# A change to a kernel

A Trainium2 kernel in raw Bass. Each change is traced through the code before it is run; then its result is given, and at the end why.

## The inputs

From the reference program:

~~~python
D_MODEL = 1024
BATCH = 1
SEQ = 512
DEPTH = 2
DEC_BATCH = 8
DEC_SEQ = 4
PAST_LEN = 1024
PAGE_SIZE = 128
N_A_LAYERS = DEPTH // 2
N_B_LAYERS = DEPTH - N_A_LAYERS
CHUNK = 128
A_WIDTH = 3 * D_MODEL // 4
A_GROUPS = 4
A_GROUP_DIM = A_WIDTH // A_GROUPS
MEM_TOKENS = 256
MEM_HEADS = 4
MEM_HEAD_DIM = 64
MEM_WIDTH = MEM_HEADS * MEM_HEAD_DIM
HEAD_DIM = 64
NSA_HEADS = A_WIDTH // HEAD_DIM
NSA_KV_HEADS = 4
GQA_GROUP = NSA_HEADS // NSA_KV_HEADS
NSA_WIDTH = NSA_HEADS * HEAD_DIM
KV_WIDTH = NSA_KV_HEADS * HEAD_DIM
N_BRANCH = 3
CMP_BLOCK = 32
CMP_STRIDE = 16
CMP_RATIO = CMP_BLOCK // CMP_STRIDE
CMP_HIDDEN = 2 * HEAD_DIM
SEL_BLOCK = 64
SEL_TOPK = 16
WINDOW = 512
SEL_Q_BLOCK = 32
ROPE_THETA = 500000.0
ROPE_DIM = HEAD_DIM // 4
D_FF = 4 * D_MODEL
DEEPNORM_ALPHA = (2.0 * DEPTH) ** 0.25
DEEPNORM_BETA = (8.0 * DEPTH) ** -0.25
LN_EPS = 1e-5
NEG = -1e30
FORCE_BONUS = 1e4
kernel_name = "yoco_gmlp_nsa_memory_decoder_step"
~~~

The reference program's inputs, by name, type and shape:

~~~text
x_prompt: float32 [1, 512, 1024]
x_sample: float32 [8, 4, 1024]
cache_cmp_kv: float32 [80, 128, 2, 4, 64]
cache_slc_kv: float32 [80, 128, 2, 4, 64]
cache_win_kv: float32 [8, 512, 2, 4, 64]
cache_mem_kv: float32 [2, 8, 256, 2, 4, 64]
page_table: int32 [8, 8]
mem_prompt: float32 [1, 256, 1024]
w_in_a: float32 [1, 1024, 1792]
ln_v_g: float32 [1, 768]
ln_v_b: float32 [1, 768]
w_spatial: float32 [1, 4, 128, 128]
b_spatial: float32 [1, 4, 128]
w_out_a: float32 [1, 1024, 1024]
w_in_b: float32 [1, 1024, 1060]
w_out_b: float32 [1, 1024, 1024]
w_kv_shared: float32 [1024, 1536]
cmp_pe: float32 [32, 2, 64]
w_phi1: float32 [32, 2, 64, 128]
w_phi2: float32 [2, 128, 64]
w_mem_kv: float32 [2, 1024, 512]
ln1_g: float32 [2, 1024]
ln1_b: float32 [2, 1024]
ln2_g: float32 [2, 1024]
ln2_b: float32 [2, 1024]
w_up: float32 [2, 1024, 4096]
w_down: float32 [2, 4096, 1024]
~~~

## The kernel

This version passes the check below. Parts that the changes do not touch are left out, as marked.

~~~python
from contextlib import ExitStack
import numpy as np
import concourse.bass as bass
from concourse import mybir
F32 = mybir.dt.float32
F32R = mybir.dt.float32r
I32 = mybir.dt.int32
ACT = mybir.ActivationFunctionType
ALU = mybir.AluOpType
AX = mybir.AxisListType.X
P = 128
D = 1024
KD = D // P
SEQ, NB, DEC = 512, 8, 4
SAMP = NB * DEC
TOK = SEQ + SAMP
HALF = TOK // 2
NQT = SEQ // P
NT = NQT + 1
AW = 768
KA = AW // P
HD = 64
NH, NG, GQ = 12, 4, 3
FF = 4096
# ... lines 25 to 40 left out
SLOT = 2048
# ... lines 42 to 74 left out
def weight_slots(w):
# ... lines 76 to 82 left out
    def down(m, half, tile):
        rows = m[half * FF // 2:(half + 1) * FF // 2, tile * P:(tile + 1) * P]
# ... lines 85 to 99 left out
IN_B = [(0, 256), (256, 256), (512, 256), (768, 146), (914, 146)]
W_MEM, W_INA, W_OUTA, W_MLP0, W_KV, W_INB, W_OUTB, W_MLP1 = 0, 4, 11, 15, 47, 53, 58, 62
N_SLOTS = 94
T_MEM, T_INA, T_OUTA, T_MLP0 = 0, 8, 22, 30
T_KV = T_MLP0 + 2 * (16 + 8)
T_INB = T_KV + 30
T_OUTB = T_INB + 25
T_MLP1 = T_OUTB + 8
def build(nc, w, o, scratch):
    with ExitStack() as ctx:
# ... lines 110 to 118 left out
        def sem(name):
            return ctx.enter_context(nc.semaphore(name))
        ps = ctx.enter_context(nc.psum_tensor("ps", [P, 8, 512], F32))
        cst = sb("cst", [P, NCONST])
        resid = sb("resid", [P, KD, TOK])
        XPAD = KD * TOK + 96
        x_hi = sb("x_hi", [P, XPAD], F32R)
        x_lo = sb("x_lo", [P, XPAD], F32R)
        w_raw = sb("w_raw", [P, 2, SLOT])
# ... lines 128 to 137 left out
        mean = sb("mean", [P, TOK])
# ... lines 139 to 168 left out
        q_mem = [sb(f"q_mem{i}", [P, NB * P], F32, at=addr[x] + 4 * KA * TOK) for i, x in enumerate(("x_hi", "x_lo"))]
# ... lines 170 to 176 left out
        def x3(t):
            return t[:, 0:KD * TOK].rearrange("p (k t) -> p k t", k=KD)
        ident = cst[:, C_ID:C_ID + P]
        ones = cst[:, C_ONE:C_ONE + P]
        def region(t, at, *shape, parts=P):
            n = int(np.prod(shape))
            v = t[0:parts, at:at + n]
            names = "abcd"[:len(shape)]
            if len(shape) == 1:
                return v
            return v.rearrange(f"p ({' '.join(names)}) -> p {' '.join(names)}",
                               **{x: s for x, s in zip(names[:-1], shape[:-1])})
# ... lines 189 to 192 left out
        split_ready = sem("split_ready")
        tile_done = sem("tile_done")
        read_act = sem("read_act")
# ... lines 196 to 219 left out
        def out_of(t):
            n = sum(x == dve_reads[t] for x in dve_reads[:t + 1])
            return (read_dve if dve_reads[t] else read_act), n
        def load_slot(sp, s, lots):
            for parts, ks, src in lots:
                n = src.shape[-1]
                dst = w_raw[parts, s % 2, 0:slot_k(s) * n].rearrange("p (k c) -> p k c", c=n)
# ... lines 227 to 253 left out
        def feature_tile(pe, par, bank, c0, nk, width, src_hi, src_lo, late=None):
# ... lines 255 to 281 left out
        def pe_token_slot(pe, s, t0, n_tok_tiles, a_hi, a_lo, width):
            pe.wait_ge(split_ready, s + 1)
            wv_hi = w_hi[:, s % 2, 0:KD * width].rearrange("p (k c) -> p k c", c=width)
            wv_lo = w_lo[:, s % 2, 0:KD * width].rearrange("p (k c) -> p k c", c=width)
            for j in range(n_tok_tiles):
                t = t0 + j
                if t >= 2:
                    pe.wait_ge(*out_of(t - 2))
                terms = []
                for k in range(KD):
                    terms += split_terms(a_hi(k, j), a_lo(k, j), wv_hi[:, k, :], wv_lo[:, k, :])
                product(ps[:, 2 * (t % 2), 0:width], terms, tile_done)
# ... lines 294 to 303 left out
        ln_hi = sem("ln_hi")
        ln_lo = sem("ln_lo")
# ... lines 306 to 320 left out
        def pool_sums(pool, src, par, ready, ready_at, ln, step, cols=slice(0, TOK)):
            pool.wait_ge(ready, ready_at)
            pool.wait_ge(sum1_done, sums_at(ln) + step)
            nc.gpsimd.tensor_tensor(sum1[:, cols], sum1[:, cols], src, ALU.add).then_inc(sum1_done, 1)
            pool.wait_ge(sq_ready, sum(LN_STEPS[:ln]) + step + 1)
            pool.wait_ge(sum2_done, sums_at(ln) + step)
            nc.gpsimd.tensor_tensor(sum2[:, cols], sum2[:, cols], sq[:, par, cols], ALU.add).then_inc(sum2_done, 1)
# ... lines 328 to 367 left out
        def half_no(j, half):
            return 16 * j + KD * half
# ... lines 370 to 379 left out
        def half_tile(pe, par, bank, c0, nk, width, src_hi, src_lo, half, midway=None):
# ... lines 381 to 391 left out
        def pe_tail(pe, j):
            tiles, per = tail_tiles(j), TAIL[j] // 2
            last = [W_OUTA + 2, W_MLP0 + 30, W_OUTB + 2, W_MLP1 + 30][j]
            if per == 2:
                nk, width, src_hi, src_lo = KD, 256, xk(x_hi), xk(x_lo)
            else:
                nk, width, src_hi, src_lo = 16, P, lambda k: h_hi[:, k, :], lambda k: h_lo[:, k, :]
            for i, (t, m) in enumerate(tiles):
                if i % per == 0:
                    pe.wait_ge(split_ready, last + i // per + 1)
                if i < 2:
                    pe.wait_ge(*out_of(t - 2))
                half_tile(pe, (last + i // per) % 2, tail_bank(j, i, 0), P * (i % per), nk, width, src_hi, src_lo,
                          0).then_inc(tail_done, 1)
            for i, (t, m) in enumerate(tiles):
# ... lines 407 to 411 left out
                half_tile(pe, (last + i // per) % 2, tail_bank(j, i, 1), P * (i % per), nk, width, src_hi, src_lo, 1,
                          midway).then_inc(tile_done, 1)
# ... lines 414 to 423 left out
        def tail_add(dve, j, i, half):
            t, m = tail_tiles(j)[i]
            r, out = resid[:, m, cols_of(half)], ps[:, tail_bank(j, i, half), 0:HALF]
            if half:
                dve.wait_ge(tile_done, t + 1)
# ... lines 429 to 437 left out
        def act_norm(act, j, half, m):
            cols = cols_of(half)
            act.wait_ge(scaled, KA + half_no(j, half) + m + 1)
            nc.scalar.activation(x_tile(x_hi, m)[:, cols] if j < 3 else resid[:, m, cols], resid[:, m, cols], ACT.Identity,
                                 bias=lnp[:, 16 * j + 8 + m:16 * j + 9 + m]).then_inc(ln_hi, 1)
        def act_tail(act, j):
# ... lines 444 to 466 left out
            if j < 3:
                for m in range(KD):
                    act.wait_ge(ln_lo, half_no(j, 1) + m + 1)
                    r = resid[:, m, cols_of(1)]
                    nc.scalar.activation(r, r, ACT.Identity, bias=lnp[:, 16 * j + 8 + m:16 * j + 9 + m]).then_inc(ln_whole, 1)
        def pool_tail(pool, j):
# ... lines 473 to 475 left out
            for half in range(2):
                pool.wait_ge(mean_ready, stat_no(j, half))
                for m in range(KD):
                    r = resid[:, m, cols_of(half)]
                    nc.gpsimd.tensor_tensor(r, r, mean[:, cols_of(half)], ALU.subtract).then_inc(centred, 1)
# ... lines 481 to 483 left out
            if j < 3:
                for m in range(KD):
                    pool.wait_ge(ln_lo, half_no(j, 0) + m + 1)
                    r = resid[:, m, cols_of(0)]
                    nc.gpsimd.tensor_scalar(r, r, lnp[:, 16 * j + 8 + m:16 * j + 9 + m], None, ALU.add).then_inc(ln_whole, 1)
        def dve_norm(dve, j, half, between=None):
            cols = cols_of(half)
            for m in range(KD + 2):
                if m == 4 and between is not None:
                    between()
                if m < KD:
                    r = resid[:, m, cols]
                    dve.wait_ge(centred, KA + half_no(j, half) + m + 1)
                    nc.vector.scalar_tensor_tensor(out=r, in0=r, scalar=lnp[:, 16 * j + m:16 * j + m + 1],
                                                   in1=rstd[:, cols], op0=ALU.mult, op1=ALU.mult).then_inc(scaled, 1)
                if m >= 2 and j < 3:
                    n = m - 2
                    dve.wait_ge(ln_hi, half_no(j, half) + n + 1)
                    nc.vector.scalar_tensor_tensor(out=x_tile(x_lo, n)[:, cols], in0=resid[:, n, cols],
                                                   scalar=lnp[:, 16 * j + 8 + n:16 * j + 9 + n],
                                                   in1=x_tile(x_hi, n)[:, cols].bitcast(F32), op0=ALU.add,
                                                   op1=ALU.subtract).then_inc(ln_lo, 1)
# ... lines 506 to 527 left out
        MLP_W, MLP_T = (W_MLP0, W_MLP1), (T_MLP0, T_MLP1)
# ... lines 529 to 535 left out
        def pe_mlp(pe, l):
            for h in range(2):
                s0, t0 = MLP_W[l] + 16 * h, MLP_T[l] + 24 * h
                up_read, down_read = out_of(t0)[1], out_of(t0 + 16)[1]
                def up(i, first, last):
# ... lines 541 to 543 left out
                    for e in range(2):
                        pe.wait_ge(split_ready, s0 + e + 1 + 2 * i)
                        for n in range(2):
                            pe.wait_ge(read_act, up_read + 2 * e + n - 2 + 4 * i)
                            feature_tile(pe, (s0 + e) % 2, 2 * ((t0 + n) % 2), P * n, KD, 256, xk(x_hi), xk(x_lo))
                def down(i, first, last):
# ... lines 550 to 552 left out
                    for e in range(2):
                        pe.wait_ge(split_ready, s0 + 8 + e + 1 + 2 * i)
                        pe.wait_ge(read_dve, down_read + e - 2 + 2 * i)
                        if first and e == 1:
                            pe.wait_ge(*out_of(t0 + 15))
# ... lines 558 to 560 left out
                def first_slots():
                    def normed(half, midway=None):
                        par = s0 % 2
                        wv_hi, wv_lo = (x[:, par, :].rearrange("p (k c) -> p k c", c=256) for x in (w_hi, w_lo))
                        for k in range(KD):
                            if midway is not None and k == 4:
                                midway()
                            pe.wait_ge(ln_lo, half_no(2 * l, half) + k + 1)
                            for n in range(2):
# ... lines 570 to 575 left out
                                if half == 1 and k == KD - 1:
                                    mm.then_inc(tile_done, 1)
                    pe.wait_ge(split_ready, s0 + 1)
                    normed(0, lambda: pe_ln_half(pe, 2 * l, 1))
                    pe.wait_ge(split_ready, s0 + 2)
# ... lines 581 to 583 left out
                    for n in range(2):
                        half_tile(pe, (s0 + 1) % 2, 5 + 2 * ((t0 + n) % 2), P * n, KD, 256, xk(x_hi), xk(x_lo),
                                  1).then_inc(tile_done, 1)
                pe.wait_ge(*out_of(t0 - 1))
                each(pe, 4, up, False, h == 0)
                pe.wait_ge(*out_of(t0 + 14))
                pe.wait_ge(h_lo_ready, 32 * l + 16 * h + 13)
                each(pe, 4, down, h == 1, True)
        def act_mlp(act, l):
            for h in range(2):
                s0, t0, q0 = MLP_W[l] + 16 * h, MLP_T[l] + 24 * h, 32 * l + 16 * h
# ... lines 595 to 597 left out
                def up(i, first, last):
                    for e in range(2):
                        if not (first and e == 0):
                            split(i, e, 0, t0 + 2 * e + 4 * i)
                        for n in range(2):
                            t, q = t0 + 2 * e + n, q0 + 2 * e + n
                            act.wait_ge(tile_done, t + 1 + 4 * i)
                            act.wait_ge(sq_h_ready, max(q - 1, 0) + 4 * i)
                            bank = 2 * (t % 2) + (4 if first and e == 1 else 0)
                            nc.scalar.activation(halves(tmp[:, n, :]), ps[:, bank:bank + 2, 0:HALF],
                                                 ACT.Relu).then_inc(read_act, 1)
                            act.wait_ge(read_act, out_of(t)[1] + 4 * i)
                            nc.scalar.activation(h_hi[:, bass.ds(4 * i + 2 * e + n, 1), :], tmp[:, n:n + 1, :],
                                                 ACT.Square).then_inc(h_hi_ready, 1)
                def down(i, first, last):
                    for e in range(2):
                        if not (last and e == 1):
                            split(i, e, 8, t0 + 16 + e + 2 * i)
                        if last:
                            continue
                        if h == 1:
                            t = t0 + 16 + e
                            act_square(act, resid[:, bass.ds(2 * i + e, 1), :], e, read_dve, out_of(t)[1] + 2 * i,
# ... lines 621 to 623 left out
        def dve_mlp(dve, l):
            for h in range(2):
                s0, t0, q0 = MLP_W[l] + 16 * h, MLP_T[l] + 24 * h, 32 * l + 16 * h
# ... lines 627 to 637 left out
                def down(i, first, last):
                    for e in range(2):
# ... lines 640 to 643 left out
                        t = t0 + 16 + e
                        dve.wait_ge(tile_done, t + 1 + 2 * i)
                        r = resid[:, bass.ds(2 * i + e, 1), :].rearrange("p a (h t) -> p (a h) t", h=2)
                        if h == 0:
                            dve.wait_ge(ln_whole, 16 * (2 * l + 1))
                            nc.vector.scalar_tensor_tensor(out=r, in0=r, scalar=ALPHA, in1=pair(t), op0=ALU.mult,
                                                           op1=ALU.add).then_inc(read_dve, 1)
                        else:
                            nc.vector.tensor_tensor(r, r, pair(t), ALU.add).then_inc(read_dve, 1)
                each(dve, 4, up, False, h == 0)
                each(dve, 4, down, h == 1)
        def pool_mlp(pool, l):
            pool_clear_sums(pool, 2 * l + 2)
            for h in range(2):
                t0, q0 = MLP_T[l] + 24 * h, 32 * l + 16 * h
                def up(i, first, last):
                    for e in range(2):
                        for n in range(2):
                            t, q = t0 + 2 * e + n, q0 + 2 * e + n
                            pool.wait_ge(read_act, out_of(t)[1] + 4 * i)
# ... lines 664 to 666 left out
                def down(i, first, last):
                    if last:
                        return
                    for e in range(2):
                        pool_sums(pool, resid[:, bass.ds(2 * i + e, 1), :].rearrange("p a t -> p (a t)"), e,
                                  read_dve, out_of(t0 + 16 + e)[1] + 2 * i, 2 * l + 2, 2 * i + e)
                each(pool, 4, up, False)
                if h == 1:
                    each(pool, 4, down, True)
        def sp_mlp(sp, l):
            m_up, m_down = w["w_up"][l].rearrange("(k p) n -> p k n", p=P), w["w_down"][l]
            for h in range(2):
                s0 = MLP_W[l] + 16 * h
                def up(i, first, last):
                    for e in range(2):
                        s = s0 + e
                        sp.wait_ge(split_ready, s - 1 + 2 * i)
                        dst = w_raw[:, s % 2, :].rearrange("p (k c) -> p k c", c=256)
                        sp.dma_start(dst, m_up[:, :, bass.ds(h * FF // 2 + 256 * e + 512 * i, 256)]).then_inc(raw_in[s % 2], 16)
                def down(i, first, last):
                    for e in range(2):
                        s = s0 + 8 + e
                        sp.wait_ge(split_ready, s - 1 + 2 * i)
                        dst = w_raw[:, s % 2, :].rearrange("p (k c) -> p k c", c=P)
                        rows = m_down[h * FF // 2:(h + 1) * FF // 2, bass.ds(P * e + 2 * P * i, P)]
                        sp.dma_start(dst, rows.rearrange("(k p) n -> p k n", p=P)).then_inc(raw_in[s % 2], 16)
                each(sp, 4, up, False)
                each(sp, 4, down, False)
        def sp_slots(sp, s0, n):
# ... lines 696 to 702 stand in the diff
        more_consts_in = sem("more_consts_in")
        half_in = sem("half_in")
        phi1_in = sem("phi1_in")
        phi1_b_in = sem("phi1_b_in")
        cmp_in = [sem("cmp_in_even"), sem("cmp_in_odd")]
        rows_ready = sem("rows_ready")
        turned = sem("turned")
        turned_act = sem("turned_act")
        turned_dve = sem("turned_dve")
        params_turned = sem("params_turned")
        params_read = sem("params_read")
        hidden = sem("hidden")
        gelued = sem("gelued")
        blocks = sem("blocks")
        blocks_read = sem("blocks_read")
        phi_hi_ready = sem("phi_hi_ready")
        phi_ready = [sem("phi_ready_keys"), sem("phi_ready_values")]
        cmp_raw = [xalt, walt]
        gel = region(arena, 16384, 2, 512)
        pe_row = region(small_rows, 3 * P, P, parts=1)
        phi1_values_in = sem("phi1_values_in")
        pe_rows = region(small_rows, 0, P, parts=32)
        ln_rows = region(small_rows, P, P, parts=76)
        pe_cols = region(small_rows, 2 * P, 32)
        def phi_tiles(t):
            return t[:, :].rearrange("p (l c n) -> p l c n", c=2, n=P)
# ... lines 729 to 731 left out
        def load_phi1(eng, dst, done):
            for e in range(2):
                src = w["w_phi1"].rearrange("(l e) c d n -> e d l c n", e=2)[e]
                for c in range(2):
                    eng.dma_start(dst[HD * e:HD * e + HD, :, c, :], src[:, :, c, :]).then_inc(done, 16)
# ... lines 737 to 775 left out
        def pool_stage0(pool):
            pool.wait_ge(rows_ready, 1)
            for h, done in enumerate((half_in, cmp_in[0])):
# ... lines 779 to 793 left out
        def pe_turn_group(pe, raw, n, n_str, first_wait):
            c, s = n // 8 % 2, n % 8
            at = raw[0:n_str, 0:STRIDE * ROW].rearrange("p (s e x) -> p s e x", s=8, e=2)
# ... lines 797 to 868 left out
        def pe_compress_hidden(pe, q, src, wts, n0, n_seq, n_str):
            for c in range(2):
# ... lines 871 to 876 left out
                for s in range(8):
                    nc.tensor.matmul(out, wts[:, s, c, :], src[:, c, s, :], start=s == 0, stop=False,
                                     skip_group_check=True)
                for s in range(8):
                    nxt = src[:, c, s, :].rearrange("p (a n) -> p a n", n=n_str)[:, :, 1:n_str]
                    mm = nc.tensor.matmul(out1, wts[:, 8 + s, c, :], nxt, start=False, stop=s == 7,
                                          skip_group_check=True)
                mm.then_inc(hidden, 1)
        def act_compress_gelu(act, q, dst, cols, cs=(0, 1)):
# ... lines 886 to 947 left out
        def act_stage0(act):
            def phi(c):
                act.wait_ge(phi1_values_in if c else phi1_in, 32)
                nc.scalar.activation(phi_tiles(phi_hi)[:, :, c, :], phi_tiles(phi_raw)[:, :, c, :], ACT.Copy).then_inc(phi_hi_ready, 1)
# ... lines 952 to 967 left out
        def dve_stage0(dve):
            def phi(c):
                dve.wait_ge(phi_hi_ready, c + 1)
                lo, raw, hi = (phi_tiles(t)[:, :, c, :] for t in (phi_lo, phi_raw, phi_hi))
                nc.vector.tensor_tensor(lo, raw, hi.bitcast(F32), ALU.subtract).then_inc(phi_ready[c], 1)
# ... lines 973 to 986 left out
            nc.vector.tensor_scalar(rows_c[:, 1:4], pages_c[:, 1:4], float(PAGE // STRIDE), cst[:, C_K8:C_K8 + 1],
                                    ALU.mult, ALU.add).then_inc(rows_ready, 1)
# ... lines 989 to 1004 left out
            for q in range(1, 5):
                if q == 4:
                    dve.wait_ge(more_consts_in, 16)
                    dve.wait_ge(pages_in, 16 * (3 + NB))
                    nc.vector.tensor_scalar(rows_s[:, :], pages_s[:, :], float(PAGE // 8), cst[:, C_K16:C_K16 + 1],
                                            ALU.mult, ALU.add).then_inc(rows_ready, 1)
# ... lines 1011 to 1033 left out
        def pool_stage1(pool):
            pool.wait_ge(turned, 48)
            pool.dma_start(x_rows[:, 0:4, :], w["x_prompt"][0].rearrange("(j p) d -> p j d", p=P)).then_inc(rows_in, 16)
            pool.dma_start(x_rows[0:SAMP, 4, :], w["x_sample"].rearrange("b t d -> (b t) d")).then_inc(rows_in, 16)
# ... lines 1038 to 1060 left out
        def act_stage1(act):
            for n in range(10, 14):
                act.wait_ge(x_turned, n + 1)
                k = 4 * (n % 2)
                nc.scalar.activation(m_hi[:, k:k + 4, (n - 10) // 2 * P:((n - 10) // 2 + 1) * P],
                                     ps[:, 4 + n % 4, :].rearrange("p (k m) -> p k m", k=4), ACT.Copy).then_inc(mem_hi_ready, 1)
            for s in range(W_MEM, W_MEM + 4):
# ... lines 1068 to 1071 left out
                if s in (W_MEM + 1, W_MEM + 2):
                    k = s - W_MEM - 1
                    nc.scalar.activation(x3(x_hi)[:, 4 * k:4 * k + 4, :], resid[:, 4 * k:4 * k + 4, :],
                                         ACT.Copy).then_inc(x_hi_ready, 1)
                for j in range(2):
                    t = 2 * s + j
                    act.wait_ge(tile_done, t + 1)
                    nc.scalar.activation(mkv[:, s // 2, j, 256 * (s % 2):256 * (s % 2) + 256],
                                         ps[:, 2 * (t % 2), 0:256], ACT.Copy).then_inc(read_act, 1)
            meet(act, 1)
        def dve_stage1(dve):
# ... lines 1083 to 1098 left out
            nc.vector.memset(x_lo[:, KD * TOK:XPAD].bitcast(F32), 0.0).then_inc(operands_ready, 1)
# ... lines 1100 to 1128 left out
        def pe_att(pe, att, sm, before=no_prep):
            duos = att["duos"]
            for k in range(len(duos) + VALUE_LAG):
# ... lines 1132 to 1153 left out
                if 0 <= v < len(duos) and duos[v]["block"] is None:
# ... lines 1155 to 1164 left out
                    for c in range(chunks):
                        for e in range(2):
                            mm = nc.tensor.matmul(ps[HD * e:HD * e + HD, u["out"] % 2, cols], u["v"](c, e), pt_place(att, u, e)[:, c, :],
                                                  start=u["opens"] and c == 0, stop=u["last"] and c == chunks - 1,
                                                  skip_group_check=True)
                    mm.then_inc(sm["summed"], 1)
        def att_copy(eng, e, att, sm, v):
# ... lines 1172 to 1175 left out
            dst = att["ptc"][u["block"]][:, e, :, :] if u["block"] is not None else \
# ... lines 1177 to 1331 left out
        def act_mem_key(act, M, sm, b):
# ... lines 1333 to 1335 left out
            nc.scalar.activation(M["kt"][:, b % 2, :, :], ps[:, M["key_bank"] + b % 2, :].rearrange("p (t m) -> p t m", t=2),
                                 ACT.Copy).then_inc(sm["kt_ready"], 1)
# ... lines 1338 to 1341 left out
        def act_mem_sums(act, M, sm):
            act.wait_ge(sm["summed"], M["past"]["summed"] + 1)
            nc.scalar.activation(M["sums"][:, 0:8 * P].rearrange("p (b c) -> p b c", b=2), ps[0:8, 0:2, :],
                                 ACT.Copy).then_inc(sm["exp_done"], 1)
        def dve_mem_queries(dve, M, sm):
            dve.wait_ge(sm["q_ready"], M["past"]["q_ready"] + 1)
            for h in range(NG):
                e, tt = h % 2, h // 2
                dst = strided(M["q"][tt][HD * e:HD * e + HD, 0, 4 * h:4 * h + 1], (P + 16, NB), (1, DEC))
# ... lines 1351 to 1431 left out
        def pool_stage2(pool):
# ... lines 1433 to 1438 left out
            pool.wait_ge(*out_of(7))
# ... lines 1440 to 1450 left out
            for m in range(KA):
                nc.gpsimd.tensor_tensor(v_t[:, m, :], v_t[:, m, :], mean[:, :], ALU.subtract).then_inc(centred, 1)
# ... lines 1453 to 1458 left out
        def pe_stage2(pe):
# ... lines 1460 to 1472 left out
            pe.wait_ge(*out_of(T_OUTA - 1))
# ... lines 1474 to 1516 left out
        def act_stage2(act):
            for s in range(W_INA, W_INA + 7):
                act_split(act, s + 1)
                for n in range(2):
                    t = T_INA + 2 * (s - W_INA) + n
                    x = t - T_INA
                    act.wait_ge(tile_done, t + 1)
                    dst = (u_t[:, x, :] if x < KA else v_t[:, x - KA, :] if x < 2 * KA else qm_a[:, x - 2 * KA, :])
                    nc.scalar.activation(halves(dst), pair(t), ACT.Gelu_apprx_tanh if x < 2 * KA else ACT.Copy).then_inc(read_act, 1)
# ... lines 1526 to 1537 left out
            for n in range(KA):
                act.wait_ge(gated, n + 1)
                nc.scalar.activation(x_tile(x_hi, n), u_t[:, n, :], ACT.Copy).then_inc(gated_hi, 1)
# ... lines 1541 to 1544 left out
        def dve_stage2(dve):
# ... lines 1546 to 1557 left out
            dve.wait_ge(*out_of(T_OUTA - 1))
# ... lines 1559 to 1569 left out
            for n in range(10):
# ... lines 1571 to 1573 left out
                width = 512 if part == 0 else AW - 512
                nc.vector.tensor_copy(v_rows[0:m, j, 512 * part:512 * part + width],
                                      ps[0:m, 4 + n % 4, 0:width]).then_inc(vt_read, 1)
# ... lines 1577 to 1607 left out
        def sp_stage2(sp):
            sp.wait_ge(tile_done, tiles_through(W_OUTA - 1))
# ... lines 1610 to 1612 left out
            sp.dma_start(o["gmlp_v"][0].rearrange("b t c -> (b t) c"), v_rows[0:SAMP, 4, :]).then_inc(v_out, 16)
# ... lines 1614 to 1616 left out
        def act_out(act, l):
            s0, t0 = (W_OUTA, T_OUTA) if l == 0 else (W_OUTB, T_OUTB)
# ... lines 1619 to 1625 left out
        def dve_out(dve, l):
            s0, t0 = (W_OUTA, T_OUTA) if l == 0 else (W_OUTB, T_OUTB)
            for s in range(s0, s0 + 2):
                dve_split(dve, s + 1)
                for n in range(2):
                    m = 2 * (s - s0) + n
                    dve.wait_ge(tile_done, t0 + m + 1)
                    if l:
                        dve.wait_ge(ln_whole, 16 * 2)
                    nc.vector.scalar_tensor_tensor(out=halves(resid[:, m, :]), in0=halves(resid[:, m, :]), scalar=ALPHA,
                                                   in1=pair(t0 + m), op0=ALU.mult, op1=ALU.add).then_inc(read_dve, 1)
            dve_split(dve, s0 + 3)
            dve_tail(dve, 2 * l)
        def pool_out(pool, l):
            t0 = T_OUTA if l == 0 else T_OUTB
# ... lines 1641 to 1652 left out
        q_rows = region(arena, 0, 5, AW)
        k_rows = region(arena, 3840, 2, 5, 256)
        v_bank = region(arena, 6400, 5, 2, 256)
        gm = region(arena, 8960, 5, 292)
# ... lines 1657 to 1660 left out
        def q_place(head):
            g, r = divmod(head, GQ)
            return (g // 2 * GQ + r) * 2 + g % 2
        Q_RUNS = [[(0, 3), (3, 1)], [(4, 2), (6, 2)], [(8, 1), (9, 3)]]
        def x_tok(t):
            return lambda k, j: t[:, k * TOK + j * P:k * TOK + (j + 1) * P]
        def rope(dve, v, pitch, heads):
# ... lines 1668 to 1677 left out
            nc.vector.tensor_tensor(b, t[2], t[3], ALU.add).then_inc(roped, 1)
# ... lines 1679 to 1681 left out
        def turn_list():
            def key_groups(br, buf):
                gr = [[(k_rows[:, buf, j, pr * P:(pr + 1) * P], P, j * P) for j in range(NQT)] for pr in range(2)]
                return gr + [[(k_rows[0:SAMP, buf, NQT, pr * P:(pr + 1) * P], SAMP, pr * SAMP) for pr in range(2)]]
            q = [[(q_rows[:, j, x * P:(x + 1) * P], P, j * P) for j in range(NQT)] for x in range(KA)]
            q += [[(q_rows[0:SAMP, NQT, x * P:(x + 1) * P], SAMP, x * SAMP) for x in range(KA)]]
            m = [[(gm[:, j, 36 + tt * P:36 + (tt + 1) * P], P, j * P) for j in range(NQT)] for tt in range(2)]
            m += [[(gm[0:SAMP, NQT, 36 + tt * P:36 + (tt + 1) * P], SAMP, tt * SAMP) for tt in range(2)]]
# ... lines 1690 to 1693 left out
        def pe_turn(pe, x):
            for i, group in enumerate(TURNS[x]):
# ... lines 1696 to 1701 left out
        def act_turned(act, x, dsts):
            for i, (dst, cols) in enumerate(dsts):
# ... lines 1704 to 1706 left out
                if len(dst.shape) == 3:
                    src = src.rearrange("p (a t) -> p a t", t=SAMP)
                nc.scalar.activation(dst, src, ACT.Copy).then_inc(heads_read, 1)
        def key_dsts(br):
            return [(k_t[:, br - 1, pr, 0:SEQ], SEQ) for pr in range(2)] + [(k_t[:, br - 1, :, SEQ:TOK], 2 * SAMP)]
# ... lines 1712 to 1714 left out
        def pe_kv_first(pe):
            def place(p):
                return ps[:, kv_bank(p), 0:256]
            def terms_of(c, j, k):
                wv_hi, wv_lo = (x[:, (W_KV + c) % 2, :].rearrange("p (k c) -> p k c", c=256) for x in (w_hi, w_lo))
                return split_terms(x_tok(x_hi)(k, j), x_tok(x_lo)(k, j), wv_hi[:, k, :], wv_lo[:, k, :])
            def normed(p0, half, midway=None):
                for k in range(KD):
                    if midway is not None and k == 4:
                        midway()
                    pe.wait_ge(ln_lo, half_no(1, half) + k + 1)
                    for p in (p0, p0 + 1):
                        for x, (lhsT, rhs) in enumerate(terms_of(*KV_FIRST[p], k)):
                            mm = nc.tensor.matmul(place(p), lhsT, rhs, start=k == 0 and x == 0, stop=k == KD - 1 and x == 2)
                        if k == KD - 1:
                            mm.then_inc(tile_done, 1)
            def plain(p):
                if p >= 4:
                    pe.wait_ge(*out_of(T_KV + p - 4))
                product(place(p), [y for k in range(KD) for y in terms_of(*KV_FIRST[p], k)], tile_done)
            pe.wait_ge(*out_of(T_KV - 1))
            pe.wait_ge(split_ready, W_KV + 1)
            normed(0, 0, lambda: pe_ln_half(pe, 1, 1))
            pe.wait_ge(split_ready, W_KV + 2)
            plain(2)
            plain(3)
            pe.wait_ge(*out_of(T_KV + 1))
# ... lines 1742 to 1756 stand in the diff
            pe.wait_ge(roped, 4)
            pe_turn(pe, 2)
            pe_turn(pe, 3)
            meet(pe, 3)
        def act_kv(act, p):
# ... lines 1762 to 1767 stand in the diff
                    act_split(act, W_KV + 2)
                act_kv(act, p)
            for c in range(2, 6):
# ... lines 1771 to 1788 stand in the diff
                            to, at = q_place(first), 64 * (first - 4 * c)
                            ins = nc.scalar.activation(strided(q_rows[:, j, to * HD:to * HD + 1], (2 * HD, n), (1, HD)),
                                                       ps[:, 2 * (t % 2), at:at + n * HD].rearrange("p (h d) -> p h d", d=HD),
                                                       ACT.Copy)
                    else:
                        ins = nc.scalar.activation(gm[:, j, 146 * (c - 3):146 * (c - 2)], ps[:, 2 * (t % 2), 0:146], ACT.Copy)
                    ins.then_inc(read_act, 1)
                if c == 0:
                    act_turned(act, 1, key_dsts(2))
                if c == 3:
                    act.wait_ge(*out_of(T_INB + 19))
                    nc.scalar.activation(gm[:, :, 0:36], gm[:, :, 0:36], ACT.Sigmoid).then_inc(gates_ready, 1)
            act_turned(act, 2, [(q_t[:, x, 0:SEQ], SEQ) for x in range(KA)] + [(q_t[:, :, SEQ:TOK], KA * SAMP)])
# ... lines 1802 to 1807 stand in the diff
                if c % 2 == 0:
                    dve.wait_ge(*out_of(T_KV + (5 * c + 4 if c else 6)))
                    rope(dve, k_rows[:, {0: 0, 2: 0, 4: 1}[c], :, :], 256, NG)
            for c in range(4):
                dve_split(dve, W_INB + c + 1)
                if c == 2:
                    dve.wait_ge(*out_of(T_INB + 14))
                    rope(dve, q_rows, AW, NH)
            dve.wait_ge(heads_read, turn_base(2) + KA + 1)
            dve.wait_ge(q_bd_clear, 1)
            for g in range(NG):
                e, pr = g % 2, g // 2
                src = strided(q_t[HD * e:HD * e + HD, pr * GQ, SEQ:SEQ + 1], (DEC, NB), (TOK, GQ), (1, DEC))
                dst = strided(q_bd[HD * e:HD * e + HD, pr, 0, 12 * g:12 * g + 1], (QROWS, NB), (DEC, GQ), (1, DEC))
                nc.vector.tensor_copy(dst, src)
            meet(dve, 3)
        def pool_stage3(pool):
            nc.gpsimd.memset(q_bd[:, :, :, :], 0.0).then_inc(q_bd_clear, 1)
            names = ("cmp", "slc", "win")
            for c in range(6):
                br, kv = c // 2, c % 2
                if kv == 0:
                    pool.wait_ge(roped, br + 1)
                else:
                    pool.wait_ge(*out_of(T_KV + 5 * c + 4))
                src = v_bank[:, :, br - 1, :] if c in (3, 5) else k_rows[:, {0: 0, 1: 1, 2: 0, 4: 1}[c], :, :]
                done = kv_out[c] if c < 2 else outputs
                pool.dma_start(o[names[br] + "_p"].rearrange("(j p) v x -> v p j x", p=P)[kv], src[:, 0:4, :]).then_inc(done, 16)
                if br < 2:
                    dst = o[names[br] + "_s"][:, kv, :]
                    pool.dma_start(dst, src[0:SAMP, NQT, :]).then_inc(done, 16)
                else:
                    for b in range(NB):
                        pool.dma_start(o["win_s"][b, 512 - DEC:512, kv, :], src[DEC * b:DEC * b + DEC, NQT, :]).then_inc(outputs, 16)
            pool.wait_ge(sums_used, sums_used_by(3))
            for b in range(2):
                pool_mem_key(pool, 1, MB, mem_b, b)
            pool.wait_ge(gates_ready, 1)
            pool.dma_start(scratch, gm[0:SAMP, NQT, 0:36]).then_inc(gates_out, 16)
            pool.wait_ge(gates_out, 16)
            for b in range(NB):
                src = bass.AP(scratch.tensor, scratch.offset + DEC * 36 * b, [[3, NH], [36, DEC], [1, 3]])
                pool.dma_start(gs[:, b, :], src).then_inc(gates_in, 16)
            pool.wait_ge(roped, 4)
            for b in range(2, 4):
                pool_mem_key(pool, 1, MB, mem_b, b)
            meet(pool, 3)
        OUT_STAGE3 = 16 * (2 * 2 + 2 * (1 + NB))
# ... lines 1856 to 1879 left out
        s_turned, s_read_a, s_read_d, s_scored, s_max, s_exp, s_normed, s_summed, s_moved, s_sum_turned, s_out = (
            sem(f"s_{x}") for x in ("turned", "read_act", "read_dve", "scored", "max", "exp", "normed",
                                    "summed", "moved", "sum_turned", "out"))
        slc_places = [w_raw[:, :, :].rearrange("p a c -> p (a c)"), xalt[:, 0:4096], xalt[:, 4096:8192]]
# ... lines 1884 to 1889 left out
        p_new = region(walt, 4608, 2, SAMP, parts=QROWS)
# ... lines 1891 to 1894 left out
        pt_n = region(walt, 5248, 2, QROWS, parts=SAMP)
# ... lines 1896 to 1911 left out
        def nsa_att(duos, outs):
            def block_duo(p):
                def scores(bank):
                    for e in range(2):
                        yield (ps[:, bank + e, 0:384].rearrange("p (r i n) -> p r i n", i=NQT, n=32), ident_r,
                               strided(cmp_r[:, 0:1], (0, GQ), (32, NQT), (1, 32)), True, False)
                    for i in range(NQT):
                        for r in range(GQ):
                            at, q = 32 * (NQT * r + i), slice(i * P, (i + 1) * P)
                            for x, (a, b) in enumerate(((q_hi[p][:, r, q], kc_hi[:, p, :]), (q_hi[p][:, r, q], kc_lo[:, p, :]),
# ... lines 1922 to 1949 left out
            def block_values(p, i):
                def values(bank):
                    rows = slice(32 * i, 32 * i + 32)
# ... lines 1953 to 1960 left out
            for p in range(2):
                for i in TILES:
# ... lines 1963 to 1967 left out
                    rows, cols = slice(GQ * p, GQ * p + GQ), slice(i * P, (i + 1) * P)
# ... lines 1969 to 1987 left out
        def act_prep(act, k):
            if k == 0:
                nc.scalar.activation(kc_hi, kc_p[:, :, :], ACT.Copy)
                nc.scalar.activation(ident_r, ident, ACT.Copy)
                nc.scalar.activation(cmp_r, cst[:, C_CMP:C_CMP + P], ACT.Copy).then_inc(prep_hi, 1)
            if k in (5, 6):
                for e in range(2):
                    h = k - 5
                    nc.scalar.activation(halves_r[HD * e:HD * e + HD, h, :, :],
                                         strided(cst[HD * h:HD * h + HD, C_ID:C_ID + 1], (C_CAUS + 384 - C_ID, 2), (1, P)),
                                         ACT.Copy).then_inc(halves_ready, 1)
            for p, x in prep_steps(k):
                hi, raw, _, scale = prep_part(p, x)
                nc.scalar.activation(hi, raw, ACT.Copy, scale=scale).then_inc(prep_hi, 1)
        def dve_prep(dve, k):
# ... lines 2003 to 2005 left out
            for p, x in prep_steps(k):
                hi, raw, lo, scale = prep_part(p, x)
# ... lines 2008 to 2011 left out
        def v_parts(place, rows, n):
            raw, split = (x.rearrange("p (s x) -> p s x", s=n) for x in (place, rows[:, :]))
# ... lines 2014 to 2049 left out
        def pe_stage4(pe):
# ... lines 2051 to 2145 left out
            def values(b):
# ... lines 2147 to 2152 left out
                for c, parts in enumerate(chunks):
                    for x, v in enumerate(parts):
                        nc.tensor.matmul(ps[0:112, 7, at:at + 256], pt_s[:, c, :], v, start=c == 0 and x == 0, stop=False,
                                         skip_group_check=True)
# ... lines 2157 to 2225 left out
        def act_stage4(act):
# ... lines 2227 to 2237 left out
            def move_sums(b):
# ... lines 2239 to 2241 left out
                nc.scalar.activation(sums_s[:, b % 2, :], ps[0:112, 7, 256 * (b % 2):256 * (b % 2) + 256],
                                     ACT.Copy).then_inc(s_moved, 1)
# ... lines 2244 to 2277 left out
        def dve_stage4(dve):
# ... lines 2279 to 2380 left out
            for g in range(NG):
                e, pr = g % 2, g // 2
                src = strided(ps[HD * e:HD * e + HD, 3, 24 * pr + 12 * e:24 * pr + 12 * e + 1], (QROWS, NB), (DEC, GQ), (1, DEC))
                dst = strided(o_s[HD * e:HD * e + HD, pr * GQ, 0:1], (DEC, NB), (SAMP, GQ), (1, DEC))
# ... lines 2385 to 2523 left out
~~~

## The check

Each version is built for the chip and then run in the instruction-level simulator with its race detector on. The run must end, and the outputs must be finite and agree with the reference within bounds. A version can fail by a data race, a semaphore race, a deadlock, NaN or inf, wrong values, a read of memory that it has not written, or a refusal by the build. The simulator fills memory that was never written with NaN and refuses most reads of bytes that still belong to an earlier tile. The race detector takes semaphore waits and drains, with what follows from them, as order. Queue order serves between TensorE's matmuls and transposes, except in the row-tile case below; on another engine it does not order a compute instruction's write after an earlier compute instruction's read, whatever the distance. It also counts as data races, when nothing orders them, two engines on one PSUM bank and 32-partition quadrant, reads included; two matmuls from different row tiles of one tiling mode into one bank and quadrant; and two Pool instructions in which different Q7 cores both read or both write the same 16 partitions, the cores being counted from each operand's start partition. A wait on an engine's compute instruction covers its earlier compute instructions. Most reads of SBUF or PSUM bytes last written under another tensor's name are refused, padding included.

## Change 1, to the kernel above

~~~diff
--- before.py
+++ after.py
@@ -696,7 +696,10 @@
             for s in range(s0, s0 + n):
                 if s >= 2:
                     sp.wait_ge(split_ready, s - 1)
+                if W_KV + 4 <= s < W_INB + 7:
+                    sp.wait_ge(tile_done, T_KV + 5 * (s - 2 - W_KV) + 1)
                 load_slot(sp, s, slots[s])
+        x_whole = sem("x_whole")
         small_in = sem("small_in")
         pages_in = sem("pages_in")
         first_page_in = sem("first_page_in")
@@ -1742,15 +1745,31 @@
             normed(4, 1)
             for p in range(6, 10):
                 plain(p)
+        x_samples = region(mean, 0, KD, SAMP)
+        def quarters(width):
+            return [(g, c, min(c + -(-width // 4), width)) for g, c in enumerate(range(0, width, -(-width // 4)))]
+        def pe_samples_slot(pe, s, t, width):
+            pe.wait_ge(*out_of(t - 2))
+            raw = w_raw[:, s % 2, 0:KD * width].rearrange("p (k c) -> p k c", c=width)
+            for k in range(KD):
+                for g, c0, c1 in quarters(width):
+                    mm = nc.tensor.matmul(ps[SAMP * g:SAMP * g + SAMP, 2 * (t % 2), 0:c1 - c0], x_samples[:, k, :], raw[:, k, c0:c1],
+                                          start=k == 0, stop=k == KD - 1, skip_group_check=True)
+            mm.then_inc(tile_done, 1)
+        def pe_rows_slot(pe, s, t0, width):
+            pe.wait_ge(split_ready, s + 1)
+            pe_samples_slot(pe, s, t0, width)
+            pe_token_slot(pe, s, t0 + 1, NQT, x_tok(x_hi), x_tok(x_lo), width)
         def pe_stage3(pe):
             pe_kv_first(pe)
+            pe.wait_ge(x_whole, 1)
             for c in range(2, 6):
-                pe_token_slot(pe, W_KV + c, T_KV + 5 * c, 5, x_tok(x_hi), x_tok(x_lo), 256)
+                pe_rows_slot(pe, W_KV + c, T_KV + 5 * c, 256)
                 if c == 3:
                     pe.wait_ge(roped, 2)
                     pe_turn(pe, 0)
             for c in range(5):
-                pe_token_slot(pe, W_INB + c, T_INB + 5 * c, 5, x_tok(x_hi), x_tok(x_lo), IN_B[c][1])
+                pe_rows_slot(pe, W_INB + c, T_INB + 5 * c, IN_B[c][1])
                 if c == 0:
                     pe.wait_ge(roped, 3)
                     pe_turn(pe, 1)
@@ -1762,6 +1781,11 @@
             c, j = KV_FIRST[p]
             act.wait_ge(tile_done, T_KV + p + 1)
             nc.scalar.activation(k_rows[:, c, j, :], ps[:, kv_bank(p), 0:256], ACT.Copy).then_inc(read_act, 1)
+        def act_samples_slot(act, t, width, place):
+            act.wait_ge(tile_done, t + 1)
+            for g, c0, c1 in quarters(width):
+                ins = nc.scalar.activation(place(c0, c1), ps[SAMP * g:SAMP * g + SAMP, 2 * (t % 2), 0:c1 - c0], ACT.Copy)
+            ins.then_inc(read_act, 1)
         def act_stage3(act):
             for p in range(2, 10):
                 if p == 7:
@@ -1771,18 +1795,24 @@
                 act_split(act, W_KV + c + 1)
                 if c in (2, 4):
                     act.wait_ge(kv_out[0 if c == 2 else 1], 32)
-                for j in range(5):
-                    t = T_KV + 5 * c + j
+                rows = v_bank[:, :, c // 2 - 1, :] if c in (3, 5) else k_rows[:, {0: 0, 1: 1, 2: 0, 4: 1}[c], :, :]
+                act_samples_slot(act, T_KV + 5 * c, 256, lambda c0, c1: rows[0:SAMP, NQT, c0:c1])
+                for j in range(NQT):
+                    t = T_KV + 5 * c + 1 + j
                     act.wait_ge(tile_done, t + 1)
-                    dst = v_bank[:, j, c // 2 - 1, :] if c in (3, 5) else k_rows[:, {0: 0, 1: 1, 2: 0, 4: 1}[c], j, :]
-                    nc.scalar.activation(dst, ps[:, 2 * (t % 2), 0:256], ACT.Copy).then_inc(read_act, 1)
+                    nc.scalar.activation(rows[:, j, :], ps[:, 2 * (t % 2), 0:256], ACT.Copy).then_inc(read_act, 1)
                 if c == 3:
                     act_turned(act, 0, key_dsts(1))
             for c in range(5):
                 if c < 4:
                     act_split(act, W_INB + c + 1)
-                for j in range(5):
-                    t = T_INB + 5 * c + j
+                if c < 3:
+                    act_samples_slot(act, T_INB + 5 * c, 256, lambda c0, c1: q_rows[0:SAMP, NQT, q_place(4 * c + c0 // HD) * HD:
+                                                                                    (q_place(4 * c + c0 // HD) + 1) * HD])
+                else:
+                    act_samples_slot(act, T_INB + 5 * c, 146, lambda c0, c1: gm[0:SAMP, NQT, 146 * (c - 3) + c0:146 * (c - 3) + c1])
+                for j in range(NQT):
+                    t = T_INB + 5 * c + 1 + j
                     act.wait_ge(tile_done, t + 1)
                     if c < 3:
                         for first, n in Q_RUNS[c]:
@@ -1802,6 +1832,8 @@
             act_turned(act, 3, [(qm_b[:, x, 0:SEQ], SEQ) for x in range(2)] + [(qm_b[:, :, SEQ:TOK], 2 * SAMP)])
             meet(act, 3)
         def dve_stage3(dve):
+            nc.vector.tensor_tensor(x_samples, x3(x_hi)[:, :, SEQ:TOK].bitcast(F32), x3(x_lo)[:, :, SEQ:TOK].bitcast(F32),
+                                    ALU.add).then_inc(x_whole, 1)
             for c in range(6):
                 if c:
                     dve_split(dve, W_KV + c + 1)
~~~

### Trace

1. Hunks in order.
 - `sp_slots`: extra wait on `tile_done` for slots W_KV+4 up to W_INB+6; new semaphore `x_whole`.
 - New PE helpers: `x_samples` (256 words of `mean`), `quarters`, `pe_samples_slot` (F32 `x_samples` against F32 `w_raw`, outputs at partitions 0/32/64/96 of bank 2*(t%2)), `pe_rows_slot`.
 - `pe_stage3`: waits `x_whole`; each slot is now one sample tile, then four token tiles.
 - `act_samples_slot`: four ACT copies to partitions 0..31.
 - `act_stage3`: the sample tile comes first; row block NQT of `k_rows`, `v_bank`, `q_rows`, `gm` is written only in 0:SAMP.
 - `dve_stage3`: a first instruction sums `x_hi` and `x_lo`, columns 512..543, into `x_samples`.

2. SP wait. For s = W_KV+4 the count is T_KV+11; the sample tile of c=2 is tile T_KV+10, so its completion makes T_KV+11. For s = W_INB (53): T_KV+21, tile T_KV+20, c=4. For s = W_INB+6 (59): T_KV+51, tile T_INB+20, c=4 of the IN_B slots. Each is the last raw read of slot s-2, which shares the buffer. Is there a cycle? The tile of slot s-2 needs slot s-2's split and earlier ACT reads, neither of which needs slot s. No cycle shows.

3. Raw data before the PE read. `pe.wait_ge(split_ready, s + 1)` follows the split, which consumed the loaded raw slot; the load is therefore covered. Slot layout: `load_slot` writes `0:slot_k(s) * n` as `(k c)`, and the helper reads `0:KD * width` in the same order.

4. Quarters. Width 256 gives 64-wide pieces; each matches one head, and `q_place(4 * c + c0 // HD)` takes c0 = 0, 64, 128, 192. Width 146 gives 0..37, 37..74, 74..111, 111..146. Both operands are F32 with K=128. Outputs start at 32g with M=32, legal column tiles. The row tile is the same for all. `start=k == 0` clears one bank on one quadrant only, as the Trainium skill's PSUM page measures it, so the four interleaved groups do not erase each other.

5. Banks and counts. T_KV = 30+48 = 78. Tile 88 uses bank 0 and waits `out_of(86)`; tile 89 uses bank 2 and waits `out_of(87)` through `pe_token_slot`; tiles 90 to 92 follow, and tile 93 is c=3's sample tile in bank 2, waiting for tile 91. The last slot starts at T_INB+20 = 128 and ends at 132. ACT waits t+1 for each, in the same order, with one increment per tile. Only the last matmul of a sample tile increments, and matmuls complete in program order. No bank conflict arises.

6. `x_samples` against other users of `mean`. The Pool reads `mean[:, cols_of(half)]` for centring; the DVE waits `centred` through half 1's m=7 in `dve_norm`, so those reads finished. Other users in the omitted tail lines cannot be checked.

7. What orders the reads of the new DVE sum? `x_hi` half 1 is written by ACT in `act_norm`, incrementing `ln_hi`. The DVE's last step in `dve_norm(j=1, half=1)` has m=9, n=7 and waits `ln_hi >= half_no(1,1) + 8` = 32. The `x_hi` read is covered. `x_lo` half 1 is written by the DVE itself: m=2 writes tile 0, m=5 writes tile 3, m=9 writes tile 7, each `.then_inc(ln_lo, 1)`. The columns are 272..543, which contain 512..543. The new instruction reads all eight tiles, tile 7 included.

8. Which wait covers tile 7? `dve_stage3` opens with the `tensor_tensor` itself; nothing waits `ln_lo >= 32` on the DVE. No `meet` can close stage 2 after the tail, as `pe_kv_first` itself waits `ln_lo, half_no(1, half) + k + 1` and takes part in the same tail. PE, ACT and Pool wait on `ln_lo`; no printed DVE line does. The DVE's `ln_hi` waits prove only ACT's progress: ACT's `act_norm` waits `scaled`, an earlier increment than the tile's `ln_lo`. Waits on `ln_hi` therefore carry nothing about the latest `x_lo` writes.

9. Does queue order suffice? The vector engine page of the Trainium skill says the DRAIN does not make a same-engine read after write safe, and measured a following `tensor_copy` reading the writer's last columns stale. Columns 512..543 are exactly the last 32 of that write. ACT elsewhere waits its own `read_act` before `ACT.Square` reads `tmp`. Lines 506 to 527, the body of the tail, are left out; a wait there could close this, but no printed line does. The read of `x_lo` stands unordered.

10. Padding of row block NQT. Previously `ps[:, ...]` filled 128 partitions of `gm[:, 4, :]`. Now only `gm[0:SAMP, NQT, ...]` is written, yet `nc.scalar.activation(gm[:, :, 0:36], gm[:, :, 0:36], ACT.Sigmoid)` still reads partitions 32..127 there. `gm` starts at word 8960 of `arena`; `gel` ends at 17408 = 2*16*544, just the size of `h_hi` plus `h_lo`. The declarations are left out, but if those alias the arena, layer 0's MLP last wrote these bytes under another name and the read is refused. `q_rows` passed whole to `rope` has the same exposure, with the body of `rope` partly unseen. `k_rows` buffers 0 and 1 were filled in full by the first ten tiles, so they hold finite data under their own name.

11. Numerics of the sum: hi plus lo restores the fp32 value closely, and an F32 product against raw weights loses nothing. No wrong value is expected.

12. Weighing. Two faults remain: the unordered DVE read of `x_lo`, met at the first instruction of stage 3, and the padding read of `q_rows`/`gm`, met some slots later and resting on unseen aliasing. The race comes first and does not depend on schedule. The forecast is a data race at the `x_samples` sum, with the refused padding read as the main alternative.

Verdict before the run: it fails with a data race (chance of passing: 10 in 100).

### Result

The version failed with a data race.

~~~text
RaceCondition: Single-core race (core 0)
READ(x_lo_52) without proper synchronization with prior op WRITE(x_lo_52) which is DVE instruction #570, but this READ is only synchronized with DVE instructions through #569.
Prior Instruction I-15675 : DVE TensorScalarPtr wait:S[ln_hi]>=30 out=[dt.float32r@x_lo_52_set+2992:[[4448, 128], [1, 272]]] in=[dt.float32@resid_50_set+2992:[[4352, 128], [1, 272]], dt.float32@lnp_67_set+29:[[76, 128], [1, 1]], dt.float32@x_hi_51_set+2992:[[4448, 128], [1, 272]]] op0=AluOpType.add reverse0=False op1=AluOpType.subtract reverse1=False apply_transpose=False is_tensor_scalar_addr=False is_scalar_tensor_tensor=True is_tensor_tensor_scan=False negate_second_output=False  update:S[ln_lo]++1
Current Instruction I-15680 : DVE TensorTensor out=[dt.float32@mean_64_set:[[544, 128], [1, 256]]] in=[dt.float32@x_hi_51_set+512:[[4448, 128], [544, 8], [1, 32]], dt.float32@x_lo_52_set+512:[[4448, 128], [544, 8], [1, 32]]] op=AluOpType.add  update:S[x_whole]++1
~~~

## Trying a fix

Steps 8 and 9: READ I-15680 covers DVE only through #569; #570 is I-15675, x_lo tile 5 (2992 = 5*544+272). Waiting for `ln_lo` 32 covers tiles 5 to 7. Step 10's exposed padding, likely aliased, gets zeros before `x_whole`, so PE and ACT follow.

~~~diff
--- before.py
+++ after.py
@@ -1833,4 +1833,7 @@
             meet(act, 3)
         def dve_stage3(dve):
+            dve.wait_ge(ln_lo, half_no(1, 1) + KD)
+            nc.vector.memset(q_rows[:, NQT, :], 0.0)
+            nc.vector.memset(gm[:, NQT, :], 0.0)
             nc.vector.tensor_tensor(x_samples, x3(x_hi)[:, :, SEQ:TOK].bitcast(F32), x3(x_lo)[:, :, SEQ:TOK].bitcast(F32),
                                     ALU.add).then_inc(x_whole, 1)
~~~

The DVE's 32nd `ln_lo` increment completes its x_lo writes before the sum reads them. The memsets precede `x_whole`, which PE awaits before the sample tiles that ACT copies, so they are ordered before those copies. The half-1 `tile_done` waits likely order them after the MLP's last reads. Risks are an unseen arena user and another unwritten padding row, such as `v_bank`'s. Passing is more likely than not. Chance of passing: 77 in 100.

The patched version passed the check.

The run confirms that the race is gone, and the patched version was not run on a chip. The wait cures the fault. The memsets rest on a guess at left-out declarations, and no run tested them alone. The sum does not need them. For the reads of `gm` that are printed, limiting the `Sigmoid` to `0:SAMP` in block `NQT` would also do; that was not run, and left-out lines may read `gm` too.

## Why change 1 failed

The check takes waits and drains as order. On the DVE, queue order does not order a read after the DVE's own earlier write. ACT's last `ln_hi` waited only for `scaled`, so awaiting it leaves the later `x_lo` writes open. Before change 1 this read did not exist. On a chip, tile 7 is read last, 224 elements in, so actual harm is unclear; not run.

The trace in hindsight. The forecast was right. Steps 7 to 9 decided it. Step 8 inferred that no `meet` closes the gap, and step 9 left the hidden tail lines open; the message settles both. Step 8 goes too far where it says that the `ln_hi` waits prove only ACT's progress: through `scaled`, the wait for 32 also covers the DVE's own instructions through #569, so tiles 0 to 4 of `x_lo` were ordered and only tiles 5 to 7 were open. Step 10 rested on aliasing in left-out declarations and on a partly hidden `rope`. The first run stopped without reporting that exposure, and the patched version clears `q_rows[:, NQT, :]` and `gm[:, NQT, :]`, so no run shows whether the padding read would have been refused.

To carry over. When a new instruction on the DVE, or on any engine other than TensorE, reads what that engine itself wrote earlier, look for a drain or a wait that covers the write. A wait on the writer's own semaphore does so. Of the waiting engine's own compute instructions, a wait on another engine's count covers only those which that other engine had waited for, directly or through further waits, and the compute instructions before them.
